# A change to a kernel

A Trainium2 kernel in raw Bass. Each change is traced through the code before it is run; then its result is given, and at the end why.

## The inputs

From the reference program:

~~~python
D_MODEL = 1024
BATCH = 1
SEQ = 256
DEPTH = 1
FOURIER_GROUPS = 4
FOURIER_GROUP_DIM = 128
D_FOURIER = FOURIER_GROUPS * FOURIER_GROUP_DIM
D_CONV = D_MODEL
CONV_WIDTH = 3
N_BRANCHES = 2
D_IN_PROJ = D_FOURIER + 3 * D_CONV + N_BRANCHES * D_MODEL
N_EXPERTS = 16
EC_CAPACITY = 2
D_EXPERT = 2048
N_MOD = 6
RMS_EPS = 1e-6
PLE_DIM = 256
EPS = 1e-6
LRU_WIDTH = 1024
LRU_BLOCKS = 8
LRU_BLOCK = LRU_WIDTH // LRU_BLOCKS
LRU_CONV = 4
LRU_C = 8.0
N_HEADS = 8
HEAD_DIM = 128
N_KV_HEADS = 2
GROUP = N_HEADS // N_KV_HEADS
ATTN_WIDTH = N_HEADS * HEAD_DIM
KV_WIDTH = N_KV_HEADS * HEAD_DIM
IDX_HEADS = 8
IDX_DIM = 64
TOPK_MAX = 256
Q_BLOCK = 128
N_BUCKETS = 32
MAX_DISTANCE = 128
D_FF = 3072
FFN_CONV = 3
IN_SPLITS = (LRU_WIDTH, LRU_WIDTH, ATTN_WIDTH, KV_WIDTH, KV_WIDTH,
             IDX_HEADS * IDX_DIM, IDX_DIM, IDX_HEADS, D_MODEL, D_MODEL)
IN_WIDTH = sum(IN_SPLITS)
DEPTH_3 = 2
N_MIXERS = 3
HEAD_DIM_3 = 64
N_HEADS_3 = D_MODEL // HEAD_DIM_3
D_FF_3 = 2816
def setup_inputs(seed=0):
    out = dict(first_inputs(seed))
    for name, value in second_inputs(seed + 1).items():
        if name != "x":
            out[name + "_2"] = value
    for name, value in third_inputs(seed + 2).items():
        if name != "x":
            out[name + "_3"] = value
    return out
def setup_inputs(seed=0):
    import zlib
    import numpy as np
    out = dict(_drawn_inputs(seed))
    spreads = {}
    factors = {'g_norm_mix': 3.415,
     'b_gate': 7.129,
     'g_norm_moe': 4.852,
     'b_router': 8.0,
     'lru_conv_b_2': 3.728,
     'lru_ba_2': 8.0,
     'lru_bx_2': 8.0,
     'q_norm_2': 7.429,
     'k_norm_2': 7.9,
     'ffn_conv_b_2': 8.0,
     'ple_norm_2': 6.779,
     'ffn1_norm_3': 8.0,
     'mix_norm_3': 8.0,
     'ffn2_norm_3': 8.0,
     'nsa_ck_pe_3': 8.0,
     'swa_sinks_3': 166.33,
     'final_norm_3': 186.408,
     'nsa_cv_pe_3': 8.0}
    for name, (base, spread) in spreads.items():
        noise = np.random.default_rng([zlib.crc32(name.encode()), seed]).standard_normal(out[name].shape)
        drawn = base * np.exp(spread * noise) if base else spread * noise
        out[name] = jnp.asarray(drawn.astype(out[name].dtype))
    for name, factor in factors.items():
        out[name] = (out[name] * factor).astype(out[name].dtype)
    return out
~~~

## The kernel

This version passes the check below. Parts that the changes do not touch are left out, as marked.

~~~python
from contextlib import ExitStack
import numpy as np
import concourse.bass as bass
from concourse import mybir
T, D = 256, 1024
P = 128
TT, DC = T // P, D // P
EPS = 1e-6
NEG = -1e30
# ... lines 10 to 15 stand in the diff
    tok = np.arange(T)
    parts = {}
# ... lines 18 to 21 left out
    cs = np.concatenate([np.cos(ang), -np.sin(ang)], 1) * norm
# ... lines 23 to 57 left out
    at, where, cols = 0, {}, []
# ... lines 59 to 79 left out
    at, where, rows = 0, {}, []
# ... lines 81 to 90 left out
        self.batch0, self.work0, self.slab0, self.kinds, self.times = {}, {}, {}, {}, {}
        self.slab0_body = {}
        self.batches = self.works = self.slabs = 0
        self.slab_end = []
    def add(self, name, kinds, frees=(), times=1, split=0):
# ... lines 96 to 99 left out
        self.batch0[name], self.work0[name], self.slab0[name] = self.batches, self.works, self.slabs
        self.kinds[name], self.times[name] = kinds, times
# ... lines 102 to 107 left out
    def done(self, name, i):
        return self.batch0[name] + i + 1
# ... lines 110 to 115 left out
def make_plan():
# ... lines 117 to 127 left out
    p.add("fourier_out", "WWWW", [3], split=1)
    p.add("mod9a", "W", [0])
# ... lines 130 to 148 stand in the diff
    p.add("q", "WWWW", [1, 3])
    p.add("lru_ri", "W" * 8, [7])
# ... lines 151 to 196 left out
def network(nc, dram, out, const_at, col_at, row_at):
# ... lines 198 to 201 left out
    plan = make_plan()
    ctx = ExitStack()
    def sb(name, shape):
        return ctx.enter_context(nc.sbuf_tensor(name, shape, fp32))
    twins = {}
    def twinned(name, shape):
        with nc.sbuf_tensor(name, shape, fp32) as plain:
            pass
        twins[name] = ctx.enter_context(nc.sbuf_tensor(f"{name}_r", shape, fp32r))
        return plain
    def sem(name):
        return ctx.enter_context(nc.semaphore(name))
# ... lines 214 to 216 left out
    ring = [twinned(f"ring{i}", [P, SLAB]) for i in range(NSLOT)]
    consts = sb("consts", [P, n_const])
    cols = sb("cols", [P, n_col])
    rows = sb("rows", [P, n_row])
    x = sb("x", [P, TT, D])
    xn = twinned("xn", [P, TT, D])
    hT = twinned("hT", [P, DC, T])
    AB, AC = twinned("AB", [P, 4096]), twinned("AC", [P, 4096])
    A = [twinned(f"A{i}", [P, 2048]) for i in range(9) if i not in (1, 2)]
    A[1:1] = [AC[:, 0:2048], AC[:, 2048:4096]]
    w_router = sb("w_router_sb", [P, DC, NE])
# ... lines 228 to 233 left out
    ones = sb("ones", [P, P])
    ones_mean = sb("ones_mean", [P, P])
    zeros = ctx.enter_context(nc.sbuf_tensor("zeros", [P, 512], bf16))
# ... lines 237 to 241 left out
    tmp = [sb(f"tmp{i}", [P, 512]) for i in range(4)]
    small = sb("small", [P, 640])
    c_pad = tmp[2][:, 0:256].rearrange("p (k m) -> p k m", m=32)
    def const(name, shape=None, **k):
        at, n = const_at[name]
        v = consts[:, at:at + n]
        return v.rearrange(shape, **k) if shape else v
    def col(name, i=0, n=1):
        return cols[:, col_at[name][0] + i:col_at[name][0] + i + n]
    def row(name):
        at, n = row_at[name]
        return rows[:, at:at + n]
    small_at = [0]
    def narrow(n):
        small_at[0] += n
        assert small_at[0] <= 640
        return small[:, small_at[0] - n:small_at[0]]
    ident = const("ident")
# ... lines 260 to 263 left out
    ss, ms, rstd = narrow(2), narrow(2), narrow(2)
# ... lines 265 to 267 left out
    modc = narrow(48)
    g_mix, g_moe = narrow(8), narrow(8)
    uf = A[0][:, 0:1024].rearrange("p (t n) -> p t n", t=TT)
    dft_v = A[1][:, :].rearrange("p (g n) -> p g n", g=4)
    f_v, f_b, f_cv, f_ga, f_gb, f_bc, f_z = (fm(A[i]) for i in (2, 3, 4, 5, 6, 1, 4))
    logit = narrow(32).rearrange("p (t e) -> p t e", t=TT)
    prob = narrow(32).rearrange("p (t e) -> p t e", t=TT)
    rmax, rsum = narrow(2), narrow(2)
    probT = tmp[0][0:NE, 0:T]
    probW = tmp[1][0:NE, 0:T]
    mask = tmp[2][0:NE, 0:T]
# ... lines 279 to 291 stand in the diff
    sq2 = fm(A[6])
    k2 = A[5][:, 0:512].rearrange("p (g t) -> p g t", g=2)
# ... lines 294 to 317 left out
    z_high, z_low = h_high, fm(twins["A4"])
    o_high, o_low = twins["hT"], fm(twins["A8"])
    def halves(name, s):
        pieces = split_areas(name, s)
        if len(pieces) == 1:
            at, area = pieces[0]
            n = area.shape[1] // 2
            pieces = [(at, area[:, 0:n]), (at + n, area[:, n:2 * n])]
        return pieces
    def split_areas(name, s):
# ... lines 328 to 334 stand in the diff
        if name in ("nsa_out", "swa_out"):
            a, b = (("A3", "A4"), ("A5", "A6"))[s]
# ... lines 337 to 379 left out
    bank = [ctx.enter_context(nc.psum_tensor(f"bank{i}", [P, 512], fp32)) for i in range(8)]
    acc = [[bank[0], bank[1]], [bank[2], bank[3]]]
# ... lines 382 to 387 stand in the diff
    fills_done = sem("fills_done")
    own = {"dve": sem("dve_own")}
    def filled(eng, name, i, it=0):
        eng.wait_ge(products_done, plan.done(name, i) + it * len(plan.kinds[name]))
    def loaded(eng, name, s, it=0):
        n = plan.slab0[name] + s
        per_pass = plan.slab0_body[name] // NSLOT * 32 if plan.times[name] > 1 else 0
        eng.wait_ge(slab_loaded[n % NSLOT], 32 * (n // NSLOT + 1) + it * per_pass)
        return ring[n % NSLOT]
    def split_number(name, s, it=0):
        return plan.split0[name] + s + 1 + it * plan.split_body[name]
    def work_bank(name, i):
        return bank[4 + plan.work(name, i) % 4]
    def copied(eng, name, i, it=0):
        w = plan.work(name, i)
        eng.wait_ge(bank_copied[w % 4], w // 4 + 1 + it * (plan.kinds[name].count("W") // 4))
    def frees(ins, name, i):
        return ins.then_inc(bank_copied[plan.work(name, i) % 4], 1)
    class Chain:
        def __init__(self, eng, which):
            self.eng, self.sem, self.n, self.off = eng, own[which], 0, 0
        def __call__(self, ins):
            ins.then_inc(self.sem, 1)
            self.n += 1
            self.eng.wait_ge(self.sem, self.n + self.off)
    def wide(a, dim, n):
        shape = list(a.shape)
        assert shape[dim] == 1
        shape[dim] = n
# ... lines 417 to 423 stand in the diff
             "low_ready", "high_norm", "h0_split", "y_high", "o_high", "hid_split", "cmp_x_ready", "cmp_in",
             "cmp_exp", "cmp_ready", "max3_ready", "exp3_done", "masks16_ready", "p3_ready", "out_ready",
             "out_stored", "low_norm", "r_diag", "r_summed", "r_row_ready", "rope_table")
    S = {n: sem(n) for n in names}
    NORMS = ["norm0", "norm1", "g_final", "norm2", "norm3", "norm4", "ffnorm0", "nsa_norm", "ffnorm1",
             "ffnorm2", "swa_norm", "ffnorm3", "final"]
# ... lines 430 to 436 stand in the diff
    block = ctx.enter_context(nc.Block())
    @block.sync
    def _(sp):
        def k_rows(w, c0, n):
            return w[:, c0:c0 + n].rearrange("(k p) n -> p k n", p=P)
        def two_halves(slot, src, n):
            dst = ring[slot][:, 0:8 * n].rearrange("p (k n) -> p k n", k=8)
            return [(dst[:, 4 * a:4 * a + 4, :], src[:, 4 * a:4 * a + 4, :]) for a in range(2)]
        def row_block(slot, w, r0, n):
            dst = ring[slot][:, 0:n * D].rearrange("p (k n) -> p k n", k=n)
# ... lines 447 to 449 left out
        def row_block_at(slot, w, r0, n):
            dst = ring[slot][:, 0:n * D].rearrange("p (k n) -> p k n", k=n)
            src = w[bass.ds(r0, n * P), :].rearrange("(k p) n -> p k n", p=P)
            h = n // 2
            return [(dst[:, 0:h, :], src[:, 0:h, :]), (dst[:, h:n, :], src[:, h:n, :])]
        def gate_up(slot, w, f0, width):
            dst = ring[slot][:, :].rearrange("p (k n) -> p k n", k=8)
            gate = w[:, bass.ds(f0, 256)].rearrange("(k p) n -> p k n", p=P)
            up = w[:, bass.ds(f0 + width, 256)].rearrange("(k p) n -> p k n", p=P)
# ... lines 459 to 464 stand in the diff
                sp.dma_start(dst, src).then_inc(slab_loaded[n % NSLOT], 16)
        def slot(name, s):
            return (plan.slab0[name] + s) % NSLOT
        def dense(name, w, n_slabs, c0=0):
            for s in range(n_slabs):
                load(name, s, two_halves(slot(name, s), k_rows(w, c0 + 512 * s, 512), 512))
        def loop(name, slab):
            body = plan.slab0_body[name]
            for s in range(body):
                load(name, s, slab(s, 0))
            with sp.Fori(1, plan.times[name]) as it:
                for s in range(body):
                    n = plan.slab0[name] + body + s
                    load(name, s, slab(s, it), after=plan.slab_end[n - NSLOT] + (it - 1) * len(plan.kinds[name]))
        def modulation(m):
            load(f"mod{m}a", 0, two_halves(slot(f"mod{m}a", 0), k_rows(dram("w_ada"), 512 * m, 512), 512))
# ... lines 481 to 488 left out
        load("fourier_out", 0, row_block(slot("fourier_out", 0), dram("w_fourier"), 0, 4))
# ... lines 490 to 507 stand in the diff
        dense("q", w_in2, 2, 2048)
        sl = slot("lru_ri", 0)
# ... lines 510 to 520 left out
            def slab(s, it):
                if s < 2:
                    return gate_up(slot(name, s), w_up, it * 512 + f0 + s * 256, width)
                return row_block_at(slot(name, s), w_down, it * 512 + f0, 4)
# ... lines 525 to 549 left out
        sl = slot("cmp_hid", 0)
# ... lines 551 to 565 left out
    def _(pe):
        mm = nc.tensor.matmul
        def open_bank(name, i, it=0):
            w = plan.work(name, i)
            if w >= 4:
                pe.wait_ge(bank_copied[w % 4], w // 4 + it * (plan.kinds[name].count("W") // 4))
            return bank[4 + w % 4]
        def slab(name, s, it=0):
            return loaded(pe, name, s, it)
        def split_slab(name, s, it=0):
# ... lines 576 to 582 left out
        def mm3(out_, lhs, rhs, start, stop):
            mm(out_, lhs[0], rhs[0], start=start, stop=False, skip_group_check=True)
            mm(out_, lhs[0], rhs[1], start=False, stop=False, skip_group_check=True)
            return mm(out_, lhs[1], rhs[0], start=False, stop=stop, skip_group_check=True)
        def h_parts(k, at=0, n=T):
            return h_high[:, k, at:at + n], h_low[:, k, at:at + n]
        def batch(ins):
            ins.then_inc(products_done, 1)
        def all_copied(name, idx):
            for i in idx:
                copied(pe, name, i)
        def normT(k, name):
            pe.wait_ge(S["xn_ready"], TT * k)
            for g in range(4):
                b = open_bank(name, g)
                for c in range(2):
                    for t in range(TT):
                        dst = b[:, c * T + t * P:c * T + (t + 1) * P]
                        chunk = slice((2 * g + c) * P, (2 * g + c + 1) * P)
                        if name == "norm1":
                            last = nc.tensor.transpose(dst, xn[:, t, chunk], ident)
# ... lines 604 to 612 stand in the diff
                        for c in range(2):
# ... lines 614 to 630 left out
        def feature_major(name, b0, s, src, n_k, n_f=4, stride=512, c0=0):
# ... lines 632 to 650 left out
        def token_major3(name, i, w, c0=256, n=256, stride=512):
            b = open_bank(name, i)
            for t in range(TT):
                for k in range(DC):
# ... lines 655 to 666 stand in the diff
            w = slab(name, s)
# ... lines 668 to 672 left out
        def clear_acc():
            for t in range(TT):
                for h in range(2):
                    mm(acc[t][h][:, :], zeros[:, 0:P], zeros[:, :], start=True, stop=False, skip_group_check=True)
        pe.wait_ge(fills_done, N_FILLS)
        pe.wait_ge(S["c_pad_ready"], 1)
        def modulation(m):
            w = slab(f"mod{m}a", 0)
            b = open_bank(f"mod{m}a", 0)
            for k in range(DC):
                j = 32 * (k % 4)
                last = mm(b[j:j + 32, :], c_pad[:, k, :], w[:, 512 * k:512 * k + 512], start=(k < 4),
                          stop=(k >= 4), tile_position=(0, j), skip_group_check=True)
            batch(last)
# ... lines 687 to 722 left out
        pe.wait_ge(inputs_loaded, N_INPUTS)
# ... lines 724 to 730 left out
        for s in range(2):
            feature_major3("conv_out", 2 * s, s, lambda k: (bc_high[:, k, :], bc_low[:, k, :]))
# ... lines 733 to 751 stand in the diff
            last = nc.tensor.transpose(b[0:NE, t * P:(t + 1) * P], prob[:, t, :], ident)
# ... lines 753 to 759 left out
        b = open_bank("slots", 0)
# ... lines 761 to 827 stand in the diff
        for s in range(2):
# ... lines 829 to 917 left out
        def gate_up_tile(name, i, w, j, it=0, parts=h_parts):
# ... lines 919 to 1164 left out
    def _(act):
        run = nc.scalar.activation
        def copy_out(name, i, dst, n=512, scale=1.0, rows_=P, it=0):
            filled(act, name, i, it)
            frees(run(dst, work_bank(name, i)[0:rows_, 0:n], ACT.Copy, scale=scale), name, i)
# ... lines 1170 to 1176 stand in the diff
                p = TT * h + t
                act.wait_ge(S["x_new"], x_parts(k, p + 1))
                run(acc[t][h][:, :], x[:, t, 512 * h:512 * h + 512], ACT.Square, scale=D ** -0.5,
                    accum_out=ss4[:, p:p + 1]).then_inc(S["squares_done"], 1)
# ... lines 1181 to 1194 left out
        def high(name, s, it=0):
            j = split_number(name, s) - 1
            if plan.times[name] == 1 and j >= 2 and not name.startswith("ffn"):
                act.wait_ge(products_done, plan.split_end[j - 2])
            w = loaded(act, name, s, it)
            for at, area in halves(name, s):
                run(area[:, :], w[:, at:at + area.shape[1]], ACT.Copy).then_inc(S["high_ready"], 1)
        def norm_out(name, gain, shift=None):
# ... lines 1203 to 1218 left out
        def modulation(m):
            copy_out(f"mod{m}a", 0, mod_part[:, :])
# ... lines 1221 to 1246 left out
        act.wait_ge(inputs_loaded, N_INPUTS)
        for s in range(10):
# ... lines 1249 to 1252 left out
            for half in range(2):
                if s < 4:
                    at = 4 * (s % 2) + 2 * half
                    dst = (f_v, f_b)[s // 2][:, at:at + 2, :]
                    copy_out(f"in{s}", half, dst.rearrange("p g t -> p (g t)"))
                if s >= 6:
                    i = 2 * (s - 6) + half
                    dst = (f_ga, f_gb)[i // 4]
                    two(f"in{s}", half, lambda f, b: run(dst[:, 2 * (i % 4) + f, :], b, ACT.Sigmoid,
                                                         bias=col("b_gate", 2 * i + f)))
            if s % 2 == 0:
                modulation(4 + s // 2)
# ... lines 1265 to 1290 stand in the diff
        act.wait_ge(S["lam_exp_in"], 1)
        run(sp_a, sp_a, ACT.Exp).then_inc(S["lam_exp_out"], 1)
# ... lines 1293 to 1507 left out
    def _(pool):
# ... lines 1509 to 1512 left out
        for dst, v in fills:
            nc.gpsimd.memset(dst, v).then_inc(fills_done, 1)
# ... lines 1515 to 1517 left out
        for dst, src in first:
            pool.dma_start(dst, src).then_inc(first_loaded, 16)
# ... lines 1520 to 1527 left out
        for dst, src in loads:
            pool.dma_start(dst, src).then_inc(inputs_loaded, 16)
        pool.wait_ge(fills_done, N_FILLS)
        def rsqrt(k):
            pool.wait_ge(S["mean_ready"], k + 1)
# ... lines 1533 to 1548 stand in the diff
            copied(pool, "bias", h)
        pool.dma_start(skew.rearrange("(p n) -> p n", p=P), bias_row[:, :, :].rearrange("p h j -> p (h j)"))\
            .then_inc(S["rows_out"], 16)
        pool.wait_ge(S["rows_out"], 16)
# ... lines 1553 to 1559 stand in the diff
    @block.vector
    def _(dve):
# ... lines 1562 to 1572 stand in the diff
        def normalise(k, rows=False):
            mean(k)
            for t in range(TT):
                dst, src = (xn, x[:, t, :]) if rows else (diag, ident)
                v.tensor_scalar(dst[:, t, :], src, rstd[:, t:t + 1], None, ALU.mult).then_inc(S["xn_ready"], 1)
        def low(name, s, it=0):
            slot = (plan.slab0[name] + s) % NSLOT
            for half, (at, area) in enumerate(halves(name, s)):
                dve.wait_ge(S["high_ready"], 2 * split_number(name, s, it) - 1 + half)
                part = slice(at, at + area.shape[1])
                ins = v.tensor_tensor(twins[f"ring{slot}"][:, part], ring[slot][:, part], area[:, :].bitcast(fp32),
                                      ALU.subtract)
            ins.then_inc(S["low_ready"], 1)
# ... lines 1586 to 1611 left out
        def x_updated(ins):
            ins.then_inc(S["x_new"], 1)
# ... lines 1614 to 1637 left out
        for dst, src in ((ident16[:, :], ident), (masks16[:, :, :].rearrange("p a s -> p (a s)"), masks_in)):
# ... lines 1639 to 1666 left out
        for half in range(2):
# ... lines 1668 to 1693 left out
            frees(v.tensor_tensor(f_z[:, two, :].rearrange("p c t -> p (c t)"), work_bank("fourier_out", i)[:, :],
                                  f_ga[:, two, :].rearrange("p c t -> p (c t)"), ALU.mult), "fourier_out", i)
        low("conv_out", 1)
        for i in range(4):
            filled(dve, "conv_out", i)
# ... lines 1699 to 1705 stand in the diff
            copied(dve, "conv_out", i)
# ... lines 1707 to 1711 left out
            v.tensor_tensor(z_low[:, two, :].rearrange("p c t -> p (c t)"), z, zh.bitcast(fp32), ALU.subtract)\
# ... lines 1713 to 1722 stand in the diff
                        link(v.tensor_tensor(tmp[t][:, :], acc[t][h][:, :], gate[:, 512 * h:512 * h + 512], ALU.mult))
# ... lines 1724 to 1744 stand in the diff
        dve.wait_ge(S["exp_ready"], 1)
        link(v.reduce_sum(rsum, logit[:, :, :], AX.X))
# ... lines 1747 to 1752 stand in the diff
        src = probT
# ... lines 1754 to 1763 left out
        frees(v.scalar_tensor_tensor(slot_of[:, :, :].rearrange("p t e -> p (t e)"),
# ... lines 1765 to 1790 stand in the diff
            .then_inc(S["lam_exp_in"], 1)
# ... lines 1792 to 1805 left out
        v.memset(ki[:, :, :], 0.0).then_inc(S["zeroed"], 1)
# ... lines 1807 to 1809 left out
        ins.then_inc(S["rel_ready"], 1)
# ... lines 1811 to 2040 left out
        for half in range(2):
# ... lines 2042 to 2049 left out
        for i, (src, pe_) in enumerate(((kp, "nsa_ck_pe_3"), (vp, "nsa_cv_pe_3"))):
# ... lines 2051 to 2129 left out
        for half in range(2):
# ... lines 2131 to 2170 left out
            v.scalar_tensor_tensor(xn[:, t, :], x[:, t, :], rstd[:, t:t + 1], row("gate_m"), ALU.mult, ALU.mult)\
# ... lines 2172 to 2202 left out
~~~

## The check

Each version is built for the chip and then run in the instruction-level simulator with its race detector on. The run must end, and the outputs must be finite and agree with the reference within bounds. A version can fail by a data race, a semaphore race, a deadlock, NaN or inf, wrong values, a read of memory that it has not written, or a refusal by the build. The simulator fills memory that was never written with NaN and refuses most reads of bytes that still belong to an earlier tile.

## Change 1, to the kernel above

~~~diff
--- before.py
+++ after.py
@@ -10,6 +10,7 @@
 NE, CAP, DE = 16, 32, 2048
 F2, F3 = 3072, 2816
 NSLOT, SLAB = 3, 4096
+NCELL = 12
 NB, BL, BS = 15, 32, 16
 def shape_constants():
     i128 = np.arange(P)
@@ -130,19 +131,22 @@
     p.add("conv_out", "WWWW", [1, 3], split=2)
     p.add("mod9b", "W")
     p.add("mod10a", "W", [0])
-    p.add("w_o", "AA", [0, 1], split=2)
+    p.add("w_o0", "A", [0], split=1)
     p.add("mod10b", "W")
+    p.add("w_o1", "A", [0], split=1)
+    p.add("norm1a", "WW")
     p.add("mod11a", "W", [0])
+    p.add("norm1b", "WW")
+    p.add("router_bias", "W")
+    p.add("router", "WW")
     p.add("mod11b", "W")
-    p.add("norm1", "WWWW")
-    p.add("router", "W")
     p.add("probsT", "W")
     p.add("maskT", "W")
     p.add("slots", "W")
-    p.add("scatterT", "W" * 8)
-    p.add("gather", "W" * 8)
-    p.add("experts", "AAAW" + "AAAW" + "W" + "AAAW" + "A", [0, 1, 2, 3, 4, 5, 6, 7, 9, 10, 11, 12], times=NE)
-    p.add("experts_end", "A")
+    p.add("gather0", "WW")
+    cells = "A" * 7 + "W"
+    p.add("experts", cells + cells + "W" + "WW" + "WW" + cells + "A", times=NE - 1)
+    p.add("experts_last", cells + cells + "W" + "WW" + cells + "AA")
     p.add("norm2", "WWWW")
     p.add("lru_x", "WWWW", [1, 3])
     p.add("lru_gate", "WWWW", [1, 3])
@@ -279,13 +283,18 @@
     top8 = narrow(8)
     maskT = narrow(32).rearrange("p (t e) -> p t e", t=TT)
     slot_of = narrow(32).rearrange("p (t e) -> p t e", t=TT)
-    sel = A[0][:, 0:1024].rearrange("p (t e s) -> p t e s", t=TT, e=NE)
-    sel_prob = AB[:, :].rearrange("p (t e g s) -> p t e g s", t=TT, e=NE, g=4)
-    scat = AC[:, :].rearrange("p (e t) -> p e t", e=NE)
-    xeT = AB[:, :].rearrange("p (c s) -> p c s", c=DC)
+    xT = hT
+    w_scaled = A[3][:, 0:128].rearrange("p (k e) -> p k e", e=NE)
+    w_shifted = A[3][:, 128:256].rearrange("p (k e) -> p k e", e=NE)
+    bias_e = narrow(16)
+    cell = [A[1], A[2], A[5], A[6], A[0], ring[0][:, 0:2048], ring[0][:, 2048:4096], ring[1][:, 0:2048],
+            ring[1][:, 2048:4096], ring[2][:, 0:2048], ring[2][:, 2048:4096], A[7]]
     xe_now = A[3][:, 0:256].rearrange("p (c s) -> p c s", c=DC)
     scat_now = A[3][:, 256:512]
     e_act, e_h, e_hT, e_y = (A[3][:, 512:1024], A[3][:, 1024:1536], A[3][:, 1536:2048], A[4][:, 0:512])
+    sel = A[4][:, 512:576].rearrange("p (t s) -> p t s", t=TT)
+    sel_prob = A[4][:, 576:832].rearrange("p (t g s) -> p t g s", t=TT, g=4)
+    xe_part = A[4][:, 832:1088].rearrange("p (c s) -> p c s", c=DC)
     l_t, l_ua, l_a, l_i, l_tmp, l_g = (fm(A[i]) for i in (0, 1, 2, 3, 4, 8))
     sp8, nsp8, sp_a, sp_b = narrow(8), narrow(8), narrow(8), narrow(8)
     q2 = fm(A[7])
@@ -328,7 +337,7 @@
         t_ = {n: twins[n][:, :] for n in ("AB", "A3", "A4", "A5", "A6", "A8")}
         if name == "swa_kv":
             return [(0, t_["AB"][:, 0:2048])]
-        if name in ("uf", "fourier_out", "conv_out", "w_o") or name.startswith("in"):
+        if name in ("uf", "fourier_out", "conv_out", "w_o0", "w_o1") or name.startswith("in"):
             if (plan.split0[name] + s) % 2 == 0:
                 return [(0, t_["AB"])]
             return [(0, twins["xn"][:, :, :].rearrange("p t d -> p (t d)")), (2048, t_["A8"])]
@@ -382,6 +391,7 @@
     products_done = sem("products_done")
     bank_copied = [sem(f"bank_copied{i}") for i in range(4)]
     slab_loaded = [sem(f"slab_loaded{i}") for i in range(NSLOT)]
+    cell_loaded = [sem(f"cell_loaded{i}") for i in range(NCELL)]
     inputs_loaded = sem("inputs_loaded")
     cols_loaded = sem("cols_loaded")
     first_loaded = sem("first_loaded")
@@ -417,7 +427,7 @@
         return a.broadcast_to(shape)
     names = ("c_act_ready", "c_pad_ready", "mod_ready", "x_new", "squares_done", "mean_ready", "rstd_ready",
              "xn_ready", "conv_ready", "z_ready", "logit_ready", "exp_ready", "prob_ready", "mask_ready",
-             "zeroed", "msq_ready", "sel_prob_ready", "expert_staged", "rel_ready", "rows_out", "bias_in",
+             "zeroed", "msq_ready", "sel_ready", "sel_prob_ready", "xe_ready", "w_scaled", "slots_ready", "e_y_ready", "rel_ready", "rows_out", "bias_in",
              "lam_exp_in", "lam_exp_out", "sp_ready", "ua_ready", "tanh_done", "decay_done", "mult_in",
              "mult_out", "scan_done", "lru_ready", "rsq_ready", "qk_ready", "relu_used", "att_in", "att_exp",
              "att_ready", "merged_ready", "conv_in", "gelu_done", "rope_ready", "final_row_in", "high_ready",
@@ -430,7 +440,16 @@
     N_FIRST, N_INPUTS, N_FILLS = 16 * 3, 16 * 8, 5
     R_NORMS = [4, 6, 7, 8, 9, 10, 11]
     def x_parts(k, n):
-        return TT * (k - 1) + n if k <= 3 else 6 + 4 * (k - 4) + n
+        return {1: 0, 2: 4, 3: 8}[k] + n if k <= 3 else 10 + 4 * (k - 4) + n
+    def squares_upto(k):
+        return (2, 6, 8, 10)[k] if k <= 3 else 10 + 4 * (k - 3)
+    E_CELLS = list(range(16)) + list(range(21, 29))
+    L_CELLS = list(range(16)) + list(range(19, 27))
+    def cell_ready(eng, i, e):
+        eng.wait_ge(cell_loaded[i % NCELL], 32 * e + 16 * (i // NCELL + 1))
+        return cell[i % NCELL]
+    E_UP, E_SCAT, E_GATHER, E_HT, E_DOWN, E_OUT = 15, 16, 17, 19, 28, 29
+    L_HT, L_DOWN, L_OUT = 17, 26, 27
     def split_norm(k):
         return k - 4
     dft_seq = const("dft_seq", "p (t n) -> p t n", t=TT)
@@ -459,6 +478,8 @@
             return [(dst[:, :, 0:256], gate), (dst[:, :, 256:512], up)]
         def load(name, s, halves, it=0, after=None):
             n = plan.slab0[name] + s
+            if 0 <= n - plan.slab0["lru_x"] < NSLOT:
+                after = plan.batch0["experts_last"] + L_CELLS[12 + 6 + 2 * (n % NSLOT)] + 1
             if n >= NSLOT:
                 sp.wait_ge(products_done, (plan.slab_end[n - NSLOT] if after is None else after))
             for dst, src in halves:
@@ -490,18 +511,43 @@
         modulation(9)
         dense("conv_out", dram("w_conv_out"), 2)
         modulation(10)
-        dense("w_o", dram("w_o"), 2)
+        dense("w_o0", dram("w_o"), 1)
+        dense("w_o1", dram("w_o"), 1, 512)
         modulation(11)
         w_gate_e, w_up_e, w_down_e = dram("w_gate_e"), dram("w_up_e"), dram("w_down_e")
-        def expert_slab(s, e):
-            sl = slot("experts", s)
-            if s < 8:
-                w = w_gate_e if s < 4 else w_up_e
-                dst = ring[sl][:, :].rearrange("p (k n) -> p k n", k=2)
-                src = w[bass.ds(e * D + (s % 4) * 256, 256), :].rearrange("(k p) n -> p k n", p=P)
-                return [(dst[:, k:k + 1, :], src[:, k:k + 1, :]) for k in range(2)]
-            return row_block_at(sl, w_down_e, e * DE + (s % 4) * 512, 4)
-        loop("experts", expert_slab)
+        def expert_cell(i, e):
+            if i < 16:
+                w = w_gate_e if i < 8 else w_up_e
+                src = w[bass.ds(e * D + (i % 8) * P, P), :]
+                dst = cell[i % NCELL][:, :]
+            else:
+                src = w_down_e[bass.ds(e * DE + (i - 16) * 256, 256), :].rearrange("(k p) n -> p k n", p=P)
+                dst = cell[i % NCELL][:, :].rearrange("p (k n) -> p k n", k=2)
+            sp.dma_start(dst, src).then_inc(cell_loaded[i % NCELL], 16)
+        def cell_used(i, e):
+            if i >= NCELL:
+                return plan.batch0["experts"] + E_CELLS[i - NCELL] + 1 + e * len(plan.kinds["experts"])
+            return plan.batch0["experts"] + E_CELLS[i + NCELL] + 1 + (e - 1) * len(plan.kinds["experts"])
+        sp.wait_ge(S["z_ready"], 4)
+        for i in range(NCELL):
+            if i in (5, 7, 9):
+                s = (i - 5) // 2
+                last = max(n for n in range(plan.slab0["lru_x"]) if n % NSLOT == s)
+                sp.wait_ge(products_done, plan.slab_end[last])
+            if i == 11:
+                sp.wait_ge(products_done, plan.done("w_o1", 0))
+            expert_cell(i, 0)
+        for i in range(NCELL, 24):
+            sp.wait_ge(products_done, cell_used(i, 0))
+            expert_cell(i, 0)
+        with sp.Fori(1, NE - 1) as e:
+            for i in range(24):
+                sp.wait_ge(products_done, cell_used(i, e))
+                expert_cell(i, e)
+        last0 = plan.batch0["experts_last"]
+        for i in range(24):
+            sp.wait_ge(products_done, cell_used(i, NE - 1) if i < NCELL else last0 + L_CELLS[i - NCELL] + 1)
+            expert_cell(i, NE - 1)
         w_in2 = dram("w_in_2")
         dense("lru_x", w_in2, 2, 0)
         dense("lru_gate", w_in2, 2, 1024)
@@ -604,9 +650,9 @@
                         else:
                             last = mm(dst, x[:, t, chunk], diag[:, t, :], start=True, stop=True)
                 batch(last)
-        def raw_normT(k, name):
-            for h in range(2):
-                banks = [open_bank(name, 2 * h + g) for g in range(2)]
+        def raw_normT(k, name, halves_=(0, 1), at=0):
+            for h in halves_:
+                banks = [open_bank(name, 2 * h + g - at) for g in range(2)]
                 for t in range(TT):
                     pe.wait_ge(S["x_new"], x_parts(k, 2 * h + t + 1))
                     for g in range(2):
@@ -655,12 +701,12 @@
                     last = mm3(b[:, t * n:(t + 1) * n], h_parts(k, t * P, P), w(k * stride + c0, n),
                                k == 0, k == DC - 1)
             batch(last)
-        def to_acc3(name, s, high, low):
+        def to_acc3(name, s, high, low, h=None):
             w = split_slab(name, s)
             for t in range(TT):
                 tile = slice(t * P, (t + 1) * P)
                 for k in range(DC):
-                    last = mm3(acc[t][s][:, :], (high[:, k, tile], low[:, k, tile]), w(512 * k, 512),
+                    last = mm3(acc[t][s if h is None else h][:, :], (high[:, k, tile], low[:, k, tile]), w(512 * k, 512),
                                k == 0, k == DC - 1)
             batch(last)
         def to_acc(name, s, src):
@@ -733,19 +779,28 @@
         modulation_sum(9)
         modulation(10)
         pe.wait_ge(S["z_ready"], 4)
-        for s in range(2):
-            to_acc3("w_o", s, z_high, z_low)
+        to_acc3("w_o0", 0, z_high, z_low, 0)
         modulation_sum(10)
+        to_acc3("w_o1", 0, z_high, z_low, 1)
+        raw_normT(1, "norm1a", (0,))
         modulation(11)
+        raw_normT(1, "norm1b", (1,), 2)
+        pe.wait_ge(inputs_loaded, N_INPUTS)
+        pe.wait_ge(S["w_scaled"], 2)
+        b = open_bank("router_bias", 0)
+        for k in range(DC):
+            last = mm(b[:, 0:NE], ones[:, :], w_shifted[:, k, :], start=(k == 0), stop=(k == DC - 1))
+        batch(last)
+        banks = [open_bank("router", t) for t in range(TT)]
+        for half in range(2):
+            all_copied("norm1a" if half == 0 else "norm1b", range(2))
+            for t in range(TT):
+                for k in range(4 * half, 4 * half + 4):
+                    last = mm(banks[t][:, 0:NE], xT[:, k, t * P:(t + 1) * P], w_scaled[:, k, :],
+                              start=(k == 0), stop=(k == DC - 1))
+                if half:
+                    batch(last)
         modulation_sum(11)
-        normT(2, "norm1")
-        all_copied("norm1", range(4))
-        b = open_bank("router", 0)
-        for t in range(TT):
-            for k in range(DC):
-                last = mm(b[:, t * NE:(t + 1) * NE], hT[:, k, t * P:(t + 1) * P], w_router[:, k, :],
-                          start=(k == 0), stop=(k == DC - 1))
-        batch(last)
         pe.wait_ge(S["prob_ready"], 1)
         b = open_bank("probsT", 0)
         for t in range(TT):
@@ -761,67 +816,73 @@
         mm(b[:, 0:NE], const("tri"), maskT[:, 0, :], start=True, stop=True)
         mm(b[:, NE:2 * NE], ones[:, :], maskT[:, 0, :], start=True, stop=False)
         batch(mm(b[:, NE:2 * NE], const("tri"), maskT[:, 1, :], start=False, stop=True))
-        pe.wait_ge(S["sel_prob_ready"], TT)
-        for i in range(8):
-            b = open_bank("scatterT", i)
-            for j in range(2):
+        pe.wait_ge(S["squares_done"], squares_upto(1))
+        clear_acc()
+        def gather(name, i, n):
+            pe.wait_ge(S["sel_ready"], n)
+            for half in range(2):
+                b = open_bank(name, i + half, n - 1 if name == "gather0" else n - 2)
+                for c in range(4):
+                    for t in range(TT):
+                        last = mm(b[:, c * CAP:(c + 1) * CAP], x[:, t, (4 * half + c) * P:(4 * half + c + 1) * P],
+                                  sel[:, t, :], start=(t == 0), stop=(t == 1))
+                batch(last)
+        def expert(name, e, it, i_hT, i_down, last_one):
+            for part in range(2):
+                b = open_bank(name, 8 * part + 7, it)
+                if part == 0:
+                    pe.wait_ge(S["xe_ready"], e + 1)
+                for k in range(DC):
+                    w = cell_ready(pe, 8 * part + k, e)
+                    for j in range(4):
+                        last = mm(b[32 * j:32 * j + 32, :], xe_now[:, k, :], w[:, 512 * j:512 * j + 512],
+                                  start=(k == 0), stop=(k == DC - 1), tile_position=(0, 32 * j),
+                                  skip_group_check=True)
+                    batch(last)
+            pe.wait_ge(S["sel_prob_ready"], e + 1)
+            b = open_bank(name, E_SCAT, it)
+            for t in range(TT):
+                last = nc.tensor.transpose(b[:, t * P:(t + 1) * P],
+                                           sel_prob[:, t, :, :].rearrange("p g s -> p (g s)"), ident)
+            batch(last)
+            if not last_one:
+                gather(name, E_GATHER, e + 2)
+            copied(pe, name, E_UP, it)
+            for half in range(2):
+                b = open_bank(name, i_hT + half, it)
+                for q in range(2):
+                    last = nc.tensor.transpose(b[:, q * P:(q + 1) * P],
+                                               e_h[:, (2 * half + q) * P:(2 * half + q + 1) * P], ident)
+                batch(last)
+            for half in range(2):
+                copied(pe, name, i_hT + half, it)
+            b = open_bank(name, i_down, it)
+            for m in range(4):
+                for hh in range(2):
+                    w = cell_ready(pe, 16 + 2 * m + hh, e)
+                    for qq in range(2):
+                        q = 2 * hh + qq
+                        for half in range(2):
+                            j = 32 * (2 * half + qq)
+                            last = mm(b[j:j + 32, :], e_hT[:, q * P + 32 * m:q * P + 32 * m + 32],
+                                      w[:, qq * D + 512 * half:qq * D + 512 * half + 512],
+                                      start=(m == 0 and hh == 0), stop=(m == 3 and hh == 1),
+                                      tile_position=(0, j), skip_group_check=True)
+                    batch(last)
+            copied(pe, name, i_down, it)
+            copied(pe, name, E_SCAT, it)
+            for half in range(2):
                 for t in range(TT):
-                    last = nc.tensor.transpose(b[:, j * T + t * P:j * T + (t + 1) * P],
-                                               sel_prob[:, t, 2 * i + j, :, :].rearrange("p g s -> p (g s)"), ident)
-            batch(last)
-        for c in range(DC):
-            b = open_bank("gather", c)
-            for t in range(TT):
-                last = mm(b[:, :], xn[:, t, c * P:(c + 1) * P], sel[:, t, :, :].rearrange("p e s -> p (e s)"),
-                          start=(t == 0), stop=(t == 1))
-            batch(last)
-        clear_acc()
-        with pe.Fori(0, NE) as e:
-            for part in range(2):
-                b = open_bank("experts", 4 * part + 3, e)
-                if part == 0:
-                    pe.wait_ge(S["expert_staged"], 2 * e + 1)
-                for m in range(4):
-                    w = slab("experts", 4 * part + m, e)
-                    for kk in range(2):
-                        k = 2 * m + kk
-                        for j in range(4):
-                            last = mm(b[32 * j:32 * j + 32, :], xe_now[:, k, :],
-                                      w[:, kk * DE + 512 * j:kk * DE + 512 * j + 512], start=(k == 0),
-                                      stop=(k == DC - 1), tile_position=(0, 32 * j), skip_group_check=True)
+                    last = mm(acc[t][half][:, :], scat_now[64 * half:64 * half + 64, t * P:(t + 1) * P],
+                              e_y[64 * half:64 * half + 64, :], start=False, stop=last_one,
+                              tile_position=(64 * half, 0), skip_group_check=True)
+                if last_one or half:
                     batch(last)
-            copied(pe, "experts", 7, e)
-            b = open_bank("experts", 8, e)
-            for q in range(4):
-                last = nc.tensor.transpose(b[:, q * P:(q + 1) * P], e_h[:, q * P:(q + 1) * P], ident)
-            batch(last)
-            copied(pe, "experts", 8, e)
-            b = open_bank("experts", 12, e)
-            for m in range(4):
-                w = slab("experts", 8 + m, e)
-                for q in range(4):
-                    for half in range(2):
-                        j = 32 * (2 * half + q % 2)
-                        last = mm(b[j:j + 32, :], e_hT[:, q * P + 32 * m:q * P + 32 * m + 32],
-                                  w[:, q * D + 512 * half:q * D + 512 * half + 512], start=(m == 0 and q < 2),
-                                  stop=(m == 3 and q >= 2), tile_position=(0, j), skip_group_check=True)
-                batch(last)
-            copied(pe, "experts", 12, e)
-            pe.wait_ge(S["expert_staged"], 2 * e + 2)
-            for t in range(TT):
-                for half in range(2):
-                    last = mm(acc[t][half][:, :], scat_now[64 * half:64 * half + 64, t * P:(t + 1) * P],
-                              e_y[64 * half:64 * half + 64, :], start=False, stop=False,
-                              tile_position=(64 * half, 0), skip_group_check=True)
-            batch(last)
-        def close_acc(name):
-            for t in range(TT):
-                for h in range(2):
-                    last = mm(acc[t][h][:, :], zeros[:, 0:P], zeros[:, :], start=False, stop=True,
-                              skip_group_check=True)
-            batch(last)
-        close_acc("experts_end")
-        normT(3, "norm2")
+        gather("gather0", 0, 1)
+        with pe.Fori(0, NE - 1) as e:
+            expert("experts", e, e, E_HT, E_DOWN, False)
+        expert("experts_last", NE - 1, 0, L_HT, L_DOWN, True)
+        normT(2, "norm2")
         all_copied("norm2", range(4))
         for s in range(2):
             feature_major("lru_x", 2 * s, s, hT, DC)
@@ -1170,7 +1231,7 @@
         def squares(k):
             for t in range(TT):
                 if k:
-                    act.wait_ge(S["x_new"], TT * (k - 1) + t + 1)
+                    act.wait_ge(S["x_new"], x_parts(k, 3 + t if k == 2 else 1 + t))
                 run(junk[:, t, :], x[:, t, :], ACT.Square, accum_out=ss[:, t:t + 1]).then_inc(S["squares_done"], 1)
         def part_squares(k, h):
             for t in range(TT):
@@ -1265,26 +1326,26 @@
         high("conv_out", 0)
         modulation(9)
         high("conv_out", 1)
-        high("w_o", 0)
-        high("w_o", 1)
+        high("w_o0", 0)
         modulation(10)
+        high("w_o1", 0)
+        part_squares(1, 0)
+        for g in range(2):
+            copy_out("norm1a", g, xT[:, 2 * g:2 * g + 2, :].rearrange("p c t -> p (c t)"))
         modulation(11)
-        act.wait_ge(S["mod_ready"], 2)
-        squares(1)
-        norm_out("norm1", g_moe, modc[:, 24:32])
+        part_squares(1, 1)
         act.wait_ge(S["logit_ready"], 1)
         run(logit[:, :, :], logit[:, :, :], ACT.Exp).then_inc(S["exp_ready"], 1)
-        for i in range(8):
-            copy_out("scatterT", i, scat[:, 2 * i:2 * i + 2, :].rearrange("p e t -> p (e t)"))
-        for c in range(DC):
-            filled(act, "gather", c)
-            frees(run(xeT[:, c, :], work_bank("gather", c)[:, :], ACT.Identity, scale=g_moe[:, c:c + 1],
-                      bias=modc[:, 24 + c:25 + c]), "gather", c)
-        with act.Fori(0, NE) as e:
-            filled(act, "experts", 3, e)
-            frees(run(e_act, work_bank("experts", 3)[:, :], ACT.Silu), "experts", 3)
-            copy_out("experts", 8, e_hT, it=e)
-            copy_out("experts", 12, e_y, it=e)
+        def expert(name, it, i_hT, i_down):
+            filled(act, name, 7, it)
+            frees(run(e_act, work_bank(name, 7)[:, :], ACT.Silu), name, 7)
+            copy_out(name, E_SCAT, scat_now, n=T, it=it)
+            for half in range(2):
+                copy_out(name, i_hT + half, e_hT[:, half * T:(half + 1) * T], n=T, it=it)
+            copy_out(name, i_down, e_y, it=it)
+        with act.Fori(0, NE - 1) as e:
+            expert("experts", e, E_HT, E_DOWN)
+        expert("experts_last", 0, L_HT, L_DOWN)
         squares(2)
         squares(3)
         norm_out("norm2", col("mix_norm_2", 0, 8))
@@ -1533,16 +1594,6 @@
             nc.gpsimd.tensor_tensor(out=rstd, in0=ms, in1=neg_half[:, 0:TT], op=ALU.pow).then_inc(S["rstd_ready"], 1)
         rsqrt(0)
         rsqrt(1)
-        for c in range(DC):
-            copied(pool, "gather", c)
-        for i in range(8):
-            copied(pool, "scatterT", i)
-        with pool.Fori(0, NE) as e:
-            body = len(plan.kinds["experts"])
-            pool.wait_ge(products_done, plan.done("experts", 7) - body + e * body)
-            nc.gpsimd.tensor_copy(xe_now[:, :, :], xeT[:, :, bass.ds(e * CAP, CAP)]).then_inc(S["expert_staged"], 1)
-            pool.wait_ge(products_done, plan.batch0["experts"] + e * body)
-            nc.gpsimd.tensor_copy(scat_now, AC[:, bass.ds(e * T, T)]).then_inc(S["expert_staged"], 1)
         rsqrt(2)
         rsqrt(3)
         for h in range(8):
@@ -1553,7 +1604,7 @@
         for t in range(TT):
             src = bass.AP(tensor=skew.tensor, offset=T - 1 - P * t, ap=[[8 * 512 - 1, P], [512, 8], [1, T]])
             pool.dma_start(bias2[:, t, :, :], src).then_inc(S["bias_in"], 16)
-        pool.wait_ge(S["x_new"], TT)
+        pool.wait_ge(S["x_new"], x_parts(1, 4))
         pool.dma_start(row("gate_m"), wide(dram("final_norm"), 0, P)).then_inc(S["final_row_in"], 16)
         for k in range(4, len(NORMS)):
             rsqrt(k)
@@ -1562,11 +1613,10 @@
         v = nc.vector
         link = Chain(dve, "dve")
         def mean(k):
-            if k <= 3:
-                dve.wait_ge(S["squares_done"], TT * (k + 1))
+            dve.wait_ge(S["squares_done"], squares_upto(k))
+            if k in (0, 2, 3):
                 v.tensor_scalar(ms, ss, 1.0 / D, EPS, ALU.mult, ALU.add).then_inc(S["mean_ready"], 1)
             else:
-                dve.wait_ge(S["squares_done"], 4 * TT + 4 * (k - 3))
                 v.scalar_tensor_tensor(ms, ss4[:, 0:2], EPS, ss4[:, 2:4], ALU.add, ALU.add)\
                     .then_inc(S["mean_ready"], 1)
             dve.wait_ge(S["rstd_ready"], k + 1)
@@ -1699,7 +1749,7 @@
             if i >= 2:
                 dve.wait_ge(S["z_ready"], i - 1)
             if i == 2:
-                low("w_o", 0)
+                low("w_o0", 0)
             two = slice(2 * i, 2 * i + 2)
             frees(v.tensor_tensor(tmp[i % 2][:, :], work_bank("conv_out", i)[:, :],
                                   f_gb[:, two, :].rearrange("p c t -> p (c t)"), ALU.mult), "conv_out", i)
@@ -1713,10 +1763,15 @@
                 .then_inc(S["z_ready"], 1)
         modulation(9)
         modulated_gain(g_moe, range(4, 10), 32, "g_norm_moe")
-        low("w_o", 1)
-        def add_acc(name, gate=None, scale=1.0, batches=(0, 1)):
+        low("w_o1", 0)
+        dve.wait_ge(S["mod_ready"], 2)
+        for dst, by in ((w_scaled, g_moe), (w_shifted, modc[:, 24:32])):
+            v.tensor_tensor(dst, w_router[:, :, :], wide(by.rearrange("p (k a) -> p k a", a=1), 2, NE), ALU.mult)\
+                .then_inc(S["w_scaled"], 1)
+        modulation(10)
+        def add_acc(names_, gate=None, scale=1.0, batches=(0, 1)):
             for h in range(2):
-                filled(dve, name, batches[h])
+                filled(dve, names_[h], batches[h])
                 for t in range(TT):
                     xs = x[:, t, 512 * h:512 * h + 512]
                     if gate is not None:
@@ -1724,21 +1779,23 @@
                         ins = v.tensor_tensor(xs, xs, tmp[t][:, :], ALU.add)
                     else:
                         ins = v.scalar_tensor_tensor(xs, acc[t][h][:, :], scale, xs, ALU.mult, ALU.add)
-                    if h == 1:
-                        x_updated(ins)
-                    elif gate is not None:
-                        link(ins)
-        add_acc("w_o", gate=row("gate_m"))
-        dve.wait_ge(S["x_new"], TT * 1)
-        normalise(1, rows=True)
-        modulation(10)
-        modulation(11)
-        filled(dve, "router", 0)
-        b = work_bank("router", 0)
-        for t in range(TT):
-            ins = v.tensor_tensor(logit[:, t, :], b[:, t * NE:(t + 1) * NE], row("b_router"), ALU.add)
-        frees(ins, "router", 0)
-        copied(dve, "router", 0)
+                    x_updated(ins)
+        add_acc(("w_o0", "w_o1"), gate=row("gate_m"), batches=(0, 0))
+        for g in range(2):
+            filled(dve, "norm1b", g)
+            frees(v.tensor_copy(xT[:, 4 + 2 * g:6 + 2 * g, :].rearrange("p c t -> p (c t)"),
+                                work_bank("norm1b", g)[:, :]), "norm1b", g)
+        filled(dve, "router_bias", 0)
+        frees(v.tensor_tensor(bias_e, work_bank("router_bias", 0)[:, 0:NE], row("b_router"), ALU.add),
+              "router_bias", 0)
+        copied(dve, "router_bias", 0)
+        mean(1)
+        for t in range(TT):
+            filled(dve, "router", t)
+            frees(v.scalar_tensor_tensor(logit[:, t, :], work_bank("router", t)[:, 0:NE], rstd[:, t:t + 1],
+                                         bias_e, ALU.mult, ALU.add), "router", t)
+        for t in range(TT):
+            copied(dve, "router", t)
         link(v.reduce_max(rmax, logit[:, :, :], AX.X))
         v.tensor_tensor(logit[:, :, :], logit[:, :, :], wide(rmax[:, :].rearrange("p (t a) -> p t a", a=1), 2, NE),
                         ALU.subtract).then_inc(S["logit_ready"], 1)
@@ -1747,6 +1804,7 @@
         link(v.reciprocal(rsum, rsum))
         v.tensor_tensor(prob[:, :, :], logit[:, :, :], wide(rsum[:, :].rearrange("p (t a) -> p t a", a=1), 2, NE),
                         ALU.mult).then_inc(S["prob_ready"], 1)
+        modulation(11)
         filled(dve, "probsT", 0)
         frees(v.tensor_copy(probT, work_bank("probsT", 0)[0:NE, 0:T]), "probsT", 0)
         copied(dve, "probsT", 0)
@@ -1765,26 +1823,50 @@
                                      work_bank("slots", 0)[:, 0:2 * NE], 1.0,
                                      maskT[:, :, :].rearrange("p t e -> p (t e)"), ALU.add, ALU.mult), "slots", 0)
         copied(dve, "slots", 0)
-        link(v.tensor_scalar(slot_of[:, :, :], slot_of[:, :, :], -1.0, None, ALU.add))
-        for t in range(TT):
-            link(v.tensor_tensor(sel[:, t, :, :], wide(const("iota", "p (a s) -> p a s", a=1), 1, NE),
-                                 wide(slot_of[:, t, :].rearrange("p (e a) -> p e a", a=1), 2, CAP), ALU.is_equal))
-        dve.wait_ge(S["prob_ready"], 1)
-        for t in range(TT):
-            for g in range(4):
-                ins = v.tensor_tensor(sel_prob[:, t, :, g, :], sel[:, t, :, :],
-                                      wide(prob[:, t, :].rearrange("p (e a) -> p e a", a=1), 2, CAP), ALU.mult)
+        v.tensor_scalar(slot_of[:, :, :], slot_of[:, :, :], -1.0, None, ALU.add).then_inc(S["slots_ready"], 1)
+        dve.wait_ge(S["slots_ready"], 1)
+        def select(e):
+            for t in range(TT):
+                ins = v.tensor_scalar(sel[:, t, :], const("iota"), slot_of[:, t, bass.ds(e, 1)], rstd[:, t:t + 1],
+                                      ALU.is_equal, ALU.mult)
+            ins.then_inc(S["sel_ready"], 1)
+        def weighted(e):
+            for t in range(TT):
+                ins = v.tensor_scalar(sel_prob[:, t, :, :], wide(const("iota", "p (a s) -> p a s", a=1), 1, 4),
+                                      slot_of[:, t, bass.ds(e, 1)], prob[:, t, bass.ds(e, 1)],
+                                      ALU.is_equal, ALU.mult)
             ins.then_inc(S["sel_prob_ready"], 1)
-        with dve.Fori(0, NE) as e:
-            filled(dve, "experts", 7, e)
-            copied(dve, "experts", 3, e)
-            frees(v.tensor_tensor(e_h, work_bank("experts", 7)[:, :], e_act, ALU.mult), "experts", 7)
-        add_acc("experts_end", gate=row("gate_f"), batches=(0, 0))
-        dve.wait_ge(S["x_new"], TT * 2)
+        def stage(name, i, it, n):
+            for half in range(2):
+                filled(dve, name, i + half, it)
+                cs = slice(4 * half, 4 * half + 4)
+                frees(v.tensor_tensor(xe_part[:, cs, :], work_bank(name, i + half)[:, 0:4 * CAP].rearrange(
+                    "p (c s) -> p c s", c=4), wide(g_moe[:, cs].rearrange("p (c a) -> p c a", a=1), 2, CAP), ALU.mult),
+                      name, i + half)
+            for half in range(2):
+                copied(dve, name, i + half, it)
+            v.tensor_tensor(xe_now[:, :, :], xe_part[:, :, :],
+                            wide(modc[:, 24:32].rearrange("p (c a) -> p c a", a=1), 2, CAP), ALU.add)\
+                .then_inc(S["xe_ready"], 1)
+        def product(name, it):
+            filled(dve, name, E_UP, it)
+            copied(dve, name, 7, it)
+            frees(v.tensor_tensor(e_h, work_bank(name, E_UP)[:, :], e_act, ALU.mult), name, E_UP)
+        select(0)
+        stage("gather0", 0, 0, 1)
+        with dve.Fori(0, NE - 1) as e:
+            weighted(e)
+            select(e + 1)
+            product("experts", e)
+            stage("experts", E_GATHER, e, e + 2)
+        weighted(NE - 1)
+        product("experts_last", 0)
+        add_acc(("experts_last", "experts_last"), gate=row("gate_f"), batches=(L_OUT, L_OUT + 1))
+        dve.wait_ge(S["x_new"], x_parts(2, 4))
         mean(2)
         x_updated(v.scalar_tensor_tensor(x[:, 0, :], x[:, 0, :], rstd[:, 0:1], row("g_final"), ALU.mult, ALU.mult))
         x_updated(v.scalar_tensor_tensor(x[:, 1, :], x[:, 1, :], rstd[:, 1:2], row("g_final"), ALU.mult, ALU.mult))
-        dve.wait_ge(S["x_new"], TT * 3)
+        dve.wait_ge(S["x_new"], x_parts(3, 2))
         lam = col("lru_lambda_2", 0, 8)
         link(v.tensor_scalar(sp_b, lam, -1.0, 0.0, ALU.mult, ALU.max))
         v.scalar_tensor_tensor(sp_a, sp_b, -2.0, lam, ALU.mult, ALU.subtract)\
~~~

### Trace

1. Hunks in order.
- `NCELL = 12`; the plan splits `w_o` and `norm1`, adds `router_bias`, `gather0` and `experts_last`, and reshapes `experts` (times 15).
- Views: `xT = hT`; `w_scaled`/`w_shifted` in A3[0:256]; 12 cells in A1, A2, A5, A6, A0, ring halves and A7; `sel`, `sel_prob`, `xe_part` in A4[512:1088]; `bias_e`.
- `split_areas` names; `cell_loaded` semaphores; new names; `x_parts`, `squares_upto`, cell index tables.
- SP: `after` for the first three lru slabs; cell loads.
- PE: split w_o, raw norm1, router, per-expert gather, last expert peeled.
- ACT: partial squares, xT copies, expert copies. Pool: staging removed, one wait changed.
- DVE: `mean`, scaled router weights, `add_acc`, select/weighted/stage/product.

2. Plan indices. `cells` is 8 batches, so `experts` is 8+8+1+2+2+8+1 = 30: gate 0-7, up 8-15, scatter 16, gather 17-18, hT 19-20, down 21-28, out 29. `E_CELLS`, `E_HT`=19, `E_DOWN`=28 and `E_OUT`=29 match. `experts_last` is 8+8+1+2+8+2 = 29: hT 17-18, down 19-26, out 27, 28. PE emits `if last_one or half: batch(last)`, one batch in the loop and two at the end. The counts agree.

3. Work banks. W batches in a loop pass are 7, 15, 16, 17, 18, 19, 20, 28: eight, so `count("W") // 4` is 2 uses per bank per pass. Each opens the bank used four W earlier. 17 needs the previous 28 (ACT), 18 needs 7 (ACT), 19 needs 15 (DVE), 20 needs 16 (ACT), 28 needs 17 (DVE stage), next 7 needs 18, next 15 needs 19, next 16 needs 20. Every one is freed without needing the batch that waits for it. PE issues in exactly this plan order. Reopening waits for the previous copy, so increments from ACT and DVE to one bank semaphore are serialised.

4. Cells. Each cell loads twice per expert, +32, and PE waits `32 * e + 16 * (i // NCELL + 1)`. e=0, i=0: 16; i=12: 32. e=7, i=0: 240; i=23: 256. e=15, i=23: 512. SP for i≥12 waits the use of i-12 in the same expert; for i<12, that of i+12 in e-1. For e=15, i<12 gives `cell_used(i, 15)`, pass 14, the last loop pass; i≥12 uses `L_CELLS[i - NCELL]`. Two loads never share a semaphore in flight, because the earlier one was consumed first; that satisfies the Trainium skill's warning on DMA semaphores in its DMA page.

5. First cell loads. `sp.wait_ge(S["z_ready"], 4)` precedes A1, A2, A5, A6, A0. The last visible reader is the `f_gb` product in the conv_out loop, ahead of the fourth z on DVE. Cells 5, 7, 9 take s = 0, 1, 2 and wait for the last slab of that ring slot, including w_o0, w_o1 and mod11a. A7 waits for `w_o1`. Part of the earlier aliasing is not printed. Splits of w_o use AB or xn/A8, none of them cells.

6. Return to slabs: lru_x slot r waits `L_CELLS[18 + 2r]`. Ring r holds cells 5+2r and 6+2r, last loaded as 17+2r and 18+2r. The later use is the one waited on. Slab lru_x+3 falls back to `slab_end` of lru_x. Closed.

7. Counters. x_new gets 4 from w_o, 4 from experts, 2 from the final gain: bases 0, 4, 8, then 10, as `x_parts` says. `squares(2)` waits 7 and 8, the second halves. Squares are 2, then 4, 2, 2: 2, 6, 8, 10, and for k≥4 10+4(k-3). xn_ready loses `normalise(1)`; norm2 needs 4 and `normT(2, "norm2")` waits `TT * 2`. Good.

8. w_o and norm1. w_o0 writes acc[t][0], banks 0 and 2; w_o1 banks 1 and 3. DVE reads bank 0 or 2 while PE fills 1 or 3. `part_squares` writes acc[t][h] only after x_new for that part, which follows DVE's read. `clear_acc` waits `squares_upto(1)` = 6. Is xT overwriting `z_high` too early, should both lie in hT? ACT's copy waits for norm1a, which PE issues after w_o1; matmuls complete in program order by the Trainium skill's tensor engine page. Closed.

9. Deadlock before the router? ACT copies mod10a between high w_o0 and w_o1; PE produces mod10a before w_o0. DVE runs low w_o1 before modulation(10), and PE's sum for 10 needs only `mod_part`. DVE then adds w_o0 while PE runs w_o1; norm1a needs x_new 2, norm1b x_new 4. Router banks reuse mod11a (ACT) and norm1b 0 (DVE). mod11b is opened after router and freed by DVE after prob; gather0's first bank then reuses it. No cycle.

10. Router inputs and arithmetic. DVE now reads `w_router`, formerly read by PE: does DVE know it has arrived? PE waited `inputs_loaded` before conv_out, and DVE has waited on conv_out batches, so the order is inherited. Shift and gain wait for `mod_ready` 2. A3[0:256] was `f_b`, dead by then. logit = rstd·(x·gw) + shift·w + b equals the old norm. Pool's `rsqrt(1)` gets mean_ready 2. Router tiles of different t have separate banks, so their interleaved starts do not clear each other.

11. Expert arithmetic. `sel` is one-hot times rstd; stage multiplies by g_moe and adds the shift. Chunks in a gather bank finish t=0, 1 before the next start, so the cleared bits do no harm. Down: start at m=0, hh=0 once per quadrant; cell 16+2m+hh with block qq is rows 128·(4m+q), as before. Output matmuls land on four cleared banks.

12. Reuse across passes. `sel` is rewritten after stage saw the previous gather filled; `sel_prob` after that same gather, which follows scatter 16. `xe_now` is rewritten after 17/18, later than 0-15; its first write follows the router's reads of w_scaled. `e_act`: the next Silu needs gate e+1, which needs xe_ready e+2, after product. `scat_now`, `e_hT`, `e_y` are written after a later PE batch than their last read. sel_ready: e+2 from select(e+1), ahead of product in DVE's order, so PE's gather cannot starve.

13. Same-engine DVE hazards: the Trainium skill's vector page says a same-engine read after write needs a semaphore. `bias_e`, logit, `xe_part` and `slot_of` each have one. The dropped `prob_ready` wait on DVE is covered by probsT, which PE made after prob_ready. In `add_acc` the removed `link(ins)` guarded no read; rewriting tmp[t] comes after a later linked instruction. Pool's `x_parts(1, 4)` = 4 protects `gate_m`.

14. Operands: `tensor_scalar` with two fp32 `[P, 1]` scalars is legal; one is at `bass.ds(e + 1, 1)`, a register offset, on which the Trainium skill does not say more. `small` grows by 16 under an assert whose total cannot be formed. Semaphores grow by well under 30.

15. Weighing. No fault found. The riskiest new access is DMA into the reused cells, closed by `cell_used` and by the `z_ready`, `slab_end` and `w_o1` waits. What remains is unprinted aliasing and the dynamic scalar operand. The forecast is a pass.

Verdict before the run: it passes the check (chance of passing: 77 in 100).

### Result

The version passed the check. It also gave the right result on a Trainium2 chip.

## Why change 1 passed

A near version deadlocked:

~~~text
DeadlockException: Deadlock detected!
simulate(): machine quiescent with 29 timeline(s) still parked — deadlock:
  core 0 I-10615: parked on SemWait { wait: SyncWait { sync_type: semaphore, id: 100, ant_name: Some("products_done"), wait_mode: sem_ge_imm, wait_value: Some(558), wait_reg: None }, receive_overhead_ns: 8 }
  core 0 I-11913: parked on SemWait { wait: SyncWait { sync_type: semaphore, id: 101, ant_name: Some("bank_copied0"), wait_mode: sem_ge_imm, wait_value: Some(59), wait_reg: None }, receive_overhead_ns: 8 }
[cut]
~~~

From that version to this one:

~~~diff
--- before.py
+++ after.py
@@ -285,6 +285,6 @@
     slot_of = narrow(32).rearrange("p (t e) -> p t e", t=TT)
     xT = hT
-    w_scaled = tmp[2][:, 0:128].rearrange("p (k e) -> p k e", e=NE)
-    w_shifted = tmp[2][:, 128:256].rearrange("p (k e) -> p k e", e=NE)
+    w_scaled = A[3][:, 0:128].rearrange("p (k e) -> p k e", e=NE)
+    w_shifted = A[3][:, 128:256].rearrange("p (k e) -> p k e", e=NE)
     bias_e = narrow(16)
     cell = [A[1], A[2], A[5], A[6], A[0], ring[0][:, 0:2048], ring[0][:, 2048:4096], ring[1][:, 0:2048],
@@ -883,5 +883,5 @@
             expert("experts", e, e, E_HT, E_DOWN, False)
         expert("experts_last", NE - 1, 0, L_HT, L_DOWN, True)
-        normT(3, "norm2")
+        normT(2, "norm2")
         all_copied("norm2", range(4))
         for s in range(2):
~~~

The easiest break is the count on `xn_ready`. `normT(k, name)` waits `TT * k`, and each `normalise` adds 2. The change removes `normalise(1, rows=True)`; norm1 now goes through `raw_normT` on raw x, and g_final uses only `mean(2)`. Before norm2, then, `xn_ready` reaches 4: norm0's 2 and norm2's 2 (both calls are left out). `normT(2, "norm2")` asks for 4. The near version's `normT(3, "norm2")` asked for 6, so the norm2 matmuls could not start. The parked waits on `products_done` 558 and `bank_copied0` 59 are likely engines queued behind that batch; the PE's own wait is not in the printed part. The rule comes from the code.

The other differing lines remove a fault that no run isolates. `c_pad` is `tmp[2][:, 0:256]`, and the near version put `w_scaled` and `w_shifted` there. The PE's `modulation(11)` reads `c_pad` after `raw_normT(1, "norm1a", (0,))`, whose `x_new` wait follows the DVE's writes. The order is fixed, so the likely effect is wrong modulation values. A3 avoids it: `xe_now` overwrites those bytes only in `stage`, after the router has read them.

The trace in hindsight. The forecast was right. Step 7 decided it: after `normalise(1)` goes, "norm2 needs 4", and that is the line the near version got wrong. Steps 10 and 12 cover the A3 placement, though without setting it against `c_pad` in `tmp[2]`. Step 5, step 10's "dead by then" for `f_b`, and step 7's `xn_ready` count of 4 (2 from norm0, 2 from norm2) rest on left-out lines. The result settles the doubts of steps 14 and 15, the register-offset scalar operand and the unprinted aliasing, as far as the check goes; the reported chip run also gave the right result.

To carry over. When a change removes one of several increments on a counting semaphore, recount every later wait whose threshold is computed from an index, such as `TT * k`. When it borrows scratch, list every view of that buffer that is still read afterwards.
